# A change to a kernel

A Trainium2 kernel in raw Bass. Each change is traced through the code before it is run; then its result is given, and at the end why.

## The inputs

From the reference program:

~~~python
D_MODEL = 1024
BATCH = 1
SEQ = 256
DEPTH = 2
CHUNK = 64
N_META = 16
N_MIXERS = 2
EPS = 1e-6
GLA_HEADS = 4
GLA_KEY = D_MODEL // 2
GLA_DK = GLA_KEY // GLA_HEADS
GLA_DV = D_MODEL // GLA_HEADS
GLA_GATE_RANK = 16
GLA_TAU = 16.0
GLA_IN = 2 * GLA_KEY + 2 * D_MODEL
ATT_HEADS = 8
ATT_HEAD_DIM = D_MODEL // ATT_HEADS
KV_LATENT = 256
IDX_HEADS = 8
IDX_DIM = 64
TOPK_MAX = 256
Q_BLOCK = 128
DSA_IN = ATT_HEADS * ATT_HEAD_DIM + KV_LATENT + IDX_HEADS * IDX_DIM + IDX_DIM + IDX_HEADS
REL_BUCKETS = 32
REL_MAX_DIST = 128
D_FF = -(-(8 * D_MODEL) // (3 * 256)) * 256
N_GLA = (DEPTH + 1) // 2
N_DSA = DEPTH // 2
N_A = DEPTH // 2
N_B = DEPTH - N_A
LEFT_CHUNKS = 8
BAND = (LEFT_CHUNKS + 1) * CHUNK
PAD = LEFT_CHUNKS * CHUNK
D_RNN = D_MODEL
LRU_BLOCKS = 8
LRU_BW = D_RNN // LRU_BLOCKS
CONV_W = 4
LRU_C = 8.0
N_HEADS = 16
HEAD_DIM = D_MODEL // N_HEADS
MAX_REL = 2 * CHUNK
MIN_REL = -(CHUNK - 1)
NREL = MAX_REL - MIN_REL + 1
D_FF_2 = 4 * D_MODEL
def setup_inputs(seed=0):
    out = dict(first_inputs(seed))
    for name, value in second_inputs(seed + 1).items():
        if name != "x":
            out[name + "_2"] = value
    return out
def setup_inputs(seed=0):
    import zlib
    import numpy as np
    out = dict(_drawn_inputs(seed))
    spreads = {}
    factors = {'dsa_g_kv': 3.384,
     'a_b_gate_2': 8.0,
     'kv_norm_2': 4.582,
     'k_norm_2': 8.0,
     'b_norm_2': 8.0,
     'b_q_norm_2': 8.0,
     'b_rel_bias_2': 7.367}
    for name, (base, spread) in spreads.items():
        noise = np.random.default_rng([zlib.crc32(name.encode()), seed]).standard_normal(out[name].shape)
        drawn = base * np.exp(spread * noise) if base else spread * noise
        out[name] = __import__('jax').numpy.asarray(drawn.astype(out[name].dtype))
    for name, factor in factors.items():
        out[name] = (out[name] * factor).astype(out[name].dtype)
    return out
~~~

## The kernel

This version passes the check below. Parts that the changes do not touch are left out, as marked.

~~~python
from contextlib import ExitStack
import concourse.bass as bass
import numpy as np
from concourse import mybir
F32 = mybir.dt.float32
F32R = mybir.dt.float32r
BF16 = mybir.dt.bfloat16
ALU = mybir.AluOpType
ACT = mybir.ActivationFunctionType
AX = mybir.AxisListType
P = 128
D = 1024
KD = D // P
META = 16
SEQ = 256
T = META + SEQ
# ... lines 17 to 20 left out
GLA_HEADS, GLA_DK, GLA_DV, RANK = 4, 128, 256, 16
# ... lines 22 to 39 left out
LINE1 = 400
NEG_INADMISSIBLE = -1.0e38
NEG_TAKEN = -3.0e38
MASKED = -1.0e30
# ... lines 44 to 50 stand in the diff
          ("dsa_c", 3), ("dsa_qidx", 4), ("dsa_q", 4), ("uk", 2), ("uv", 2), ("dsa_q2nd", 4), ("dsa_out", 8),
          ("ffn1_in", 2 * FFT), ("ffn1_out", 3 * KD),
          ("lru_in", 18), ("lru_out", 8), ("mlp0_in", FF2T), ("mlp0_out", 4 * KD),
          ("k2", 8), ("q2", 8), ("v2", 8), ("o2", 8), ("mlp1_in", FF2T), ("mlp1_out", 4 * KD)]
LRU_IN = ["r0", "r1", "r2", "r3", "r4", "r5", "g0", "r6", "r7", "y0", "y1", "g1", "y2", "y3", "y4", "y5", "y6", "y7"]
LRU_BANK = {t: i for i, t in enumerate(t for t in LRU_IN if t[0] != "g")}
FIRST, UNITS = {}, 0
for _name, _n in PHASES:
    FIRST[_name] = UNITS
    UNITS += _n
MT_OF = [("k", 4), ("v", 8), ("q", 4), ("r", 8), ("gla_out", 8), ("ffn0_in", 44), ("ffn0_out", 8),
         ("dsa_c", 3), ("dsa_qidx", 4), ("dsa_q", 4), ("dsa_q2nd", 4), ("dsa_out", 8),
         ("ffn1_in", 44), ("ffn1_out", 8), ("lru_in", 16), ("lru_out", 8),
# ... lines 64 to 69 left out
COLS = {}
# ... lines 71 to 75 left out
    COLS[_name] = _c
    _c += _n
NCOLS = _c
# ... lines 79 to 105 left out
def skewed_biases(rel_bias, rel2):
# ... lines 107 to 109 left out
    bias2 = rel2[:, ::-1][:, at].transpose(1, 0, 2).copy()
# ... lines 111 to 119 left out
def build(nc, hT, weights, cols, w_a2, bias1_rows, bias2_rows, constants, outT):
    ctx = ExitStack()
    with ctx:
        def sb(name, shape, dt=F32):
# ... lines 124 to 130 stand in the diff
        h = sb("h", [P, KD, T])
        x_pad = sb("x_pad", [P, 32])
        x_hi_rows = sb("x_hi", [P, KD * ROW + 64], F32R)
        x_lo_rows = sb("x_lo", [P, KD * ROW + 64], F32R)
        x_pad_behind = sb("x_pad_behind", [P, 16])
        x_hi, x_lo = (Rows(tile, origin=-META) for tile in (x_hi_rows, x_lo_rows))
# ... lines 137 to 146 left out
        par = sb("par", [P, NCOLS])
# ... lines 148 to 176 left out
        dtot = get("dtot", [P, 4, len(CHUNKS)])
        k_tok = get("k_tok", [P, 2, GLA_HEADS * GLA_DK])
        v_tok = get("v_tok", [P, 2, D])
        S = get("S", [P, 2, GLA_HEADS, GLA_DV])
# ... lines 181 to 186 stand in the diff
        stack, get = region()
        gate_s = get("gate_s", [P, 2, T])
        up_s = get("up_s", [P, 2, T])
# ... lines 190 to 278 left out
        pa = [bank("pa0"), bank("pa1")]
        pt = bank("pt")
# ... lines 281 to 286 left out
        raw_loaded = [sem(f"raw_loaded{s}") for s in range(RING)]
        hi_ready = sem("hi_ready")
        lo_ready = sem("lo_ready")
        units_used = sem("units_used")
        acc_free = sem("acc_free")
        h_loaded = [sem(f"h_loaded{n}") for n in range(4)]
# ... lines 293 to 297 left out
        x_ready = sem("x_ready")
# ... lines 299 to 303 left out
        def s_(name):
            if name not in sems:
                sems[name] = sem(name)
            return sems[name]
# ... lines 308 to 312 left out
        def col(name, n=0):
            return par[:, COLS[name] + n:COLS[name] + n + 1]
        def dcol(name, n):
            return par[:, bass.ds(n + COLS[name], 1)]
        def tile_read(phase, n=0):
            return n + (MT[phase] + 1)
        NORMS = ["mix0", "ffn0", "mix1", "ffn1", "final", "mlp0", "att2", "mlp1"]
        NORM = {n: k for k, n in enumerate(NORMS)}
        XB = {"mix0": 0, "ffn0": 8, "mix1": 16, "ffn1": 24, "lru": 33, "mlp0": 42, "att2": 51, "mlp1": 60}
        block = ctx.enter_context(nc.Block())
# ... lines 323 to 335 stand in the diff
            sp.dma_start(con[:, :], constants).then_inc(in_loaded, 16)
            def reload_rings(first, stop):
                with sp.Fori(first, stop) as i:
                    for s in range(RING):
                        sp.wait_ge(lo_ready, i * RING + (s + 1 - RING))
                        sp.dma_start(w_raw[:, s, :], weights[bass.ds(i * RING + s, 1), :, :]
                                     .rearrange("a p n -> p (a n)")).then_inc(raw_loaded[s], 16)
            gate_units = [FIRST["lru_in"] + e for e, item in enumerate(LRU_IN) if item[0] == "g"]
            ring_a, ring_b = (gate_units[0] + RING) // RING, (gate_units[1] + RING) // RING + 1
            reload_rings(1, ring_a)
            for u in range(ring_a * RING, ring_b * RING):
                if u - RING in gate_units:
                    sp.wait_ge(units_used, u + 1 - RING)
                else:
                    sp.wait_ge(lo_ready, u + 1 - RING)
                sp.dma_start(w_raw[:, u % RING, :], weights[u, :, :]).then_inc(raw_loaded[u % RING], 16)
            reload_rings(ring_b, UNITS // RING)
            for u in range(UNITS // RING * RING, UNITS):
                sp.wait_ge(lo_ready, u + 1 - RING)
                sp.dma_start(w_raw[:, u % RING, :], weights[u, :, :]).then_inc(raw_loaded[u % RING], 16)
            for n0, n1 in ((0, 2), (2, 4), (4, 6), (6, 7), (7, 8)):
                sp.wait_ge(acc_free, tile_read("mlp1_out", n1 - 1))
                sp.dma_start(outT[:, n0:n1, :], h[:, n0:n1, META:T]).then_inc(s_("out_stored"), 16)
            sp.wait_ge(s_("out_stored"), 80)
        @block.gpsimd
        def _(pool):
            allt, xt = slice(0, T), slice(META, T)
            def add_squares(norm, tok):
                k = NORM[norm]
                two = norm == "final"
# ... lines 366 to 373 left out
                with pool.Fori(2, KD) as n:
# ... lines 375 to 377 left out
                        .then_inc(sq_added, 1)
                    if two:
                        pool.wait_ge(s_("sqg_ready"), n + 1)
# ... lines 381 to 386 stand in the diff
            for n in (2, 3):
                pool.wait_ge(sq_ready, n + 1)
                pool.wait_ge(sq_added, n - 1)
                pool.tensor_tensor(sqsum[:, :], sqsum[:, :], sq[:, n, :], ALU.add).then_inc(sq_added, 1)
            for c, (lo, hi) in enumerate(CHUNKS):
                pool.wait_ge(s_("osq_ready"), c + 1)
                pairs = o_sq[:, :, lo:hi].rearrange("p (g two) t -> p g two t", two=2)
                pool.tensor_tensor(o_sq2[:, :, lo:hi], pairs[:, :, 0, :], pairs[:, :, 1, :], ALU.add)\
                    .then_inc(s_("osq_added"), 1)
            add_squares("ffn0", allt)
            add_squares("mix1", allt)
# ... lines 398 to 403 left out
            for norm in ("ffn1", "final"):
                add_squares(norm, xt)
# ... lines 406 to 409 left out
            for i in range(LATE_SQUARES):
                pool.wait_ge(s_("sq2_hi_ready"), i + 1)
                pool.tensor_tensor(sq2_lo[:, i % 4, :], sq2[:, i % 4, :], sq2_hi[:, i % 4, :].bitcast(F32),
                                   ALU.subtract).then_inc(s_("sq2_lo_ready"), 1)
# ... lines 414 to 423 left out
        def _(act):
            def split_hi(u, slot, turns):
                act.wait_ge(raw_loaded[slot], 16 * (turns + 1))
                if not (isinstance(u, int) and u < RING):
                    act.wait_ge(units_used, u - RING + 1)
                nc.scalar.copy(w_hi[:, slot, :], w_raw[:, slot, :]).then_inc(hi_ready, 1)
# ... lines 430 to 436 left out
            def make_x(gain, n, tok, hi=x_hi):
                nc.scalar.activation(hi[:, n, tok], h[:, n, tok], ACT.Copy, scale=col(gain, n)).then_inc(xhi_ready, 1)
# ... lines 439 to 441 left out
            def square(n, tok, dyn=False):
                nn = bass.ds(n, 1) if dyn else slice(n, n + 1)
                nc.scalar.activation(sq[:, nn, tok], h[:, nn, tok], ACT.Square).then_inc(sq_ready, 1)
            def root(norm, tok):
                act.wait_ge(stat_ready, NORM[norm] + 1)
                nc.scalar.activation(std[:, tok], stat[:, 0:tok.stop - tok.start], ACT.Sqrt, bias=eps[:, 0:1], scale=1.0 / D)\
                    .then_inc(std_ready, 1)
            def residual(phase, kunits, gain, tok, hi=x_hi):
                for n in range(KD):
# ... lines 451 to 453 left out
                    square(n, tok)
                    if gain:
                        make_x(gain, n, tok, hi)
                    if gain == "final_a":
# ... lines 458 to 460 left out
            allt, xt = slice(0, T), slice(META, T)
            st = slice(0, SEQ)
            def split_next(*units):
                for u in units:
# ... lines 465 to 484 stand in the diff
            for n in range(4):
                act.wait_ge(s_("z_ready"), n + 1)
                nc.scalar.activation(zabs[:, n, :], z[:, n, :], ACT.Abs).then_inc(s_("zabs_ready"), 1)
            act.wait_ge(s_("act_awake"), 1)
            nc.scalar.activation(spl[:, :], par[:, COLS["lam"]:COLS["lam"] + 8], ACT.Abs).then_inc(s_("lam_abs"), 1)
            split_next(10)
# ... lines 491 to 494 left out
            split_next(11)
# ... lines 496 to 499 left out
            split_next(12, 13, 14)
# ... lines 501 to 509 left out
            for c, (lo, hi) in enumerate(CHUNKS):
# ... lines 511 to 517 left out
                nc.scalar.activation(o_T[:, :, lo:hi], o_ps, ACT.Copy, scale=GLA_DK ** -0.5).then_inc(s_("o_copied"), 1)
# ... lines 519 to 524 left out
            def lead_gated(n):
                act.wait_ge(s_("gated"), n + 1)
                nc.scalar.copy(ga_hi[:, n, allt], o_T[:, n, :]).then_inc(s_("ga_hi_ready"), 1)
# ... lines 528 to 537 left out
            def gated_mlp(layer, tok):
                norm = f"ffn{layer}"
# ... lines 540 to 586 left out
            for n in range(2):
                act.wait_ge(s_("cn_ready"), n + 1)
                nc.scalar.copy(c_hi[:, n, :], c_T[:, n, :]).then_inc(s_("chi_ready"), 1)
# ... lines 590 to 600 left out
            for i in range(8):
# ... lines 602 to 607 left out
                nc.scalar.copy(kh[:, i, :], acc[i % 4][:, 0:T]).then_inc(s_("kh_copied"), 1)
# ... lines 609 to 611 left out
            for g in range(6):
# ... lines 613 to 622 left out
                nc.scalar.copy(vh[0:n, b, k * 512:(k + 1) * 512], acc[g % 4][0:n, :]).then_inc(s_("vh_copied"), 1)
            nc.scalar.copy(ident_r[:, :], ident).then_inc(s_("ident_r_ready"), 1)
            for m in range(2):
                ahead("dsa_q2nd", m)
            for t in range(2 * ATT_HEADS + 4):
                if 2 <= t < 2 * ATT_HEADS + 2:
# ... lines 629 to 633 left out
                    nc.scalar.copy(pt1[:, k % 2, 0:n], trans1[k % 2][:, 0:n]).then_inc(s_("pt1_ready"), 1)
# ... lines 635 to 644 left out
                if t >= 4 and t % 2 == 0:
                    hd = t // 2 - 2
                    act.wait_ge(s_("pv1"), 2 * hd + 2)
                    nc.scalar.copy(at_hi[:, hd, :], acc[hd % 4][:, 0:SEQ]).then_inc(s_("at_hi_ready"), 1)
            residual("dsa_out", 1, "norm_ffn1", xt, xs_hi)
            gated_mlp(1, xt)
            def split_lru(*numbers):
                for k in numbers:
                    u = FIRST["lru_in"] + k
                    split_hi(u, u % RING, u // RING)
            def pass_gates(k):
                u = FIRST["lru_in"] + k
                act.wait_ge(raw_loaded[u % RING], 16 * (u // RING + 1))
                act.wait_ge(hi_ready, u)
                act.nop().then_inc(hi_ready, 1)
            split_lru(3)
            act.wait_ge(s_("sumg_ready"), 1)
            nc.scalar.activation(std[:, xt], pa[0][:, 0:SEQ], ACT.Sqrt, bias=eps[:, 3:4], scale=1.0 / D)\
                .then_inc(s_("std_lru"), 1)
            act.wait_ge(stat_ready, NORM["final"] + 1)
            nc.scalar.activation(std_final[:, xt], stat[:, 0:SEQ], ACT.Sqrt, bias=eps[:, 0:1], scale=1.0 / D)\
                .then_inc(std_ready, 1)
            def first_tap(n):
                act.wait_ge(acc_free, tile_read("lru_in", LRU_BANK[f"r{n}"]))
                nc.scalar.activation(cv[:, n % 2, 0, :], rec[:, n, 0:SEQ], ACT.Identity, scale=col("conv_w", n),
                                     bias=col("conv_b", n)).then_inc(s_("tap0_ready"), 1)
            def gate(n):
                if n % 4 < 3:
                    act.wait_ge(s_("gate_psum"), 3 * (n // 4) + n % 4 + 1)
                else:
                    act.wait_ge(units_used, FIRST["lru_in"] + LRU_IN.index(f"g{n // 4}") + 1)
# ... lines 676 to 693 left out
            def gelu(first, stop):
                act.wait_ge(acc_free, tile_read("lru_in", LRU_BANK[f"y{stop - 1}"]))
                nc.scalar.activation(gelu_s[:, first:stop, :], gate2[:, first:stop, :], ACT.Gelu_apprx_tanh)\
                    .then_inc(s_("gelu_ready"), 1)
            def lead_out(n):
                act.wait_ge(s_("lru_mid"), n + 1)
                nc.scalar.copy(lr_hi[:, n, :], b_s[:, n, :]).then_inc(s_("lr_hi_ready"), 1)
# ... lines 701 to 774 left out
            def square2(i, src):
# ... lines 776 to 781 left out
                nc.scalar.copy(sq2_hi[:, i % 4, :], sq2[:, i % 4, :]).then_inc(s_("sq2_hi_ready"), 1)
            for m in range(KD):
# ... lines 784 to 790 left out
                if m == 0:
                    nc.scalar.copy(hsel[:, :], con[:, C_HSEL:C_HSEL + 16 * KD + P]).then_inc(s_("hsel_ready"), 1)
                if m == 5:
                    nc.scalar.copy(hbrd[:, :], con[:, C_HBRD:C_HBRD + D]).then_inc(s_("hbrd_ready"), 1)
# ... lines 795 to 798 left out
            def query_unit(m):
                ahead("q2", m)
                if m == 1:
                    act.wait_ge(s_("k2rs_ready"), 1)
                    nc.scalar.copy(k2rs_hi[:, :], k2rs[:, :]).then_inc(s_("k2rs_hi_ready"), 1)
# ... lines 804 to 811 left out
            def attention_step(t, cast=None):
                if 3 <= t < HEADS2 + 3:
# ... lines 814 to 818 left out
                    nc.scalar.copy(pt2[:, k % 2, 0:c], pt[:, 0:c]).then_inc(s_("pt2_ready"), 1)
# ... lines 820 to 831 left out
                if t >= 5 and t % 2:
                    m = (t - 5) // 2
                    act.wait_ge(s_("pv2"), 2 * m + 2)
                    nc.scalar.copy(o2_hi[:, m, st], acc[2 + m % 2][:, 0:SEQ]).then_inc(s_("o2_hi_ready"), 1)
# ... lines 836 to 862 left out
        def _(pe):
            def unit(u, slot, out, xh, xl, tok, first, last, ntiles=TILES, k0=0, gate=None):
                pe.wait_ge(lo_ready, u + 1)
                for n in range(ntiles):
                    if gate is not None:
                        pe.wait_ge(gate[0], gate[1] + k0 + n + 1)
                    wh = w_hi[:, slot, n * P:(n + 1) * P]
                    wl = w_lo[:, slot, n * P:(n + 1) * P]
# ... lines 871 to 875 left out
            def four(phase, k, mt, stride, i, xh, xl, tok, gate=None, kunits=1, ktail=TILES, norm=None, norm_at=0,
                     first_x=None):
                n = tok.stop - tok.start
                for j in range(4):
                    m = mt + j + (4 * i if stride else 0)
                    if not (isinstance(m, int) and m < 4):
                        pe.wait_ge(acc_free, m - 3)
                    for c in range(kunits):
                        b = FIRST[phase] + k + kunits * j + c
                        u = b + stride * i if stride else b
                        hi, lo = first_x if first_x and j == 0 else (xh, xl)
                        unit(u, b % RING, acc[j][:, 0:n], hi, lo, tok, c == 0, c == kunits - 1,
                             ktail if c == kunits - 1 else TILES, TILES * c, gate if j == 0 else None)
                    if norm and j == norm_at:
                        sum_squares(*norm)
            def sum_squares(norm, tok):
                if norm == "final":
                    pe.wait_ge(s_("sqg_added"), KD - 1)
                    nc.tensor.matmul(pa[0][:, 0:SEQ], ones[:, :], sqg_sum[:, tok], start=True, stop=True)\
                        .then_inc(s_("sumg_ready"), 1)
                pe.wait_ge(sq_added, (KD - 1) * (NORM[norm] + 1))
                nc.tensor.matmul(stat[:, 0:tok.stop - tok.start], ones[:, :], sqsum[:, tok], start=True, stop=True)\
                    .then_inc(stat_ready, 1)
            def residual(phase, xh, xl, tok, kunits, ktail, gate):
                for i in range(2):
                    four(phase, 0, MT[phase], 4 * kunits, i, xh, xl, tok, gate, kunits, ktail)
            allt, xt = slice(0, T), slice(META, T)
            st = slice(0, SEQ)
            def wait_later(norm):
                pe.wait_ge(x_ready, XB[norm] + KD + 1)
            pe.wait_ge(setup, 5)
            def keep_warm(out, count):
# ... lines 908 to 926 stand in the diff
                unit(u, u % RING, acc[k % 4][:, 0:T], x_hi, x_lo, allt, True, True)
                if k == 0:
                    pe.wait_ge(s_("a1_ready"), 1)
# ... lines 930 to 933 left out
            def project_r(k):
                pe.wait_ge(acc_free, tile_read("r", k - 2) if k >= 2 else tile_read("q", k))
                u = FIRST["r"] + k
                unit(u, u % RING, acc[k % 2][:, 0:T], x_hi, x_lo, allt, True, True)
            def tile_products(u, n, out, xh, xl):
                wh = w_hi[:, u % RING, n * P:(n + 1) * P]
                wl = w_lo[:, u % RING, n * P:(n + 1) * P]
                nc.tensor.matmul(out, wh, xh[:, n, allt], start=n == 0, stop=False)
                nc.tensor.matmul(out, wh, xl[:, n, allt], start=False, stop=False)
                return nc.tensor.matmul(out, wl, xh[:, n, allt], start=False, stop=n == TILES - 1)
# ... lines 944 to 1012 left out
            pe.wait_ge(lo_ready, u + 1)
# ... lines 1014 to 1020 left out
            pe.wait_ge(lo_ready, u + 1)
# ... lines 1022 to 1032 left out
            pe.wait_ge(lo_ready, u + 2)
# ... lines 1034 to 1044 left out
            def gated_mlp(layer, tok):
                norm = f"ffn{layer}"
                xh, xl = (xs_hi, xs_lo) if layer else (x_hi, x_lo)
                four(f"{norm}_in", 0, MT[f"{norm}_in"], 4, 0, xh, xl, tok, (x_ready, XB[norm]), norm=(norm, tok))
                if layer:
                    wait_later(norm)
# ... lines 1051 to 1100 left out
            for i in range(8):
                k, j = i // 4, i % 4
                u = FIRST["uk"] + k
                if j == 0:
                    pe.wait_ge(lo_ready, u + 1)
# ... lines 1106 to 1109 left out
                for c in range(2):
                    wh = w_hi[:, u % RING, (2 * j + c) * P:(2 * j + c + 1) * P]
                    wl = w_lo[:, u % RING, (2 * j + c) * P:(2 * j + c + 1) * P]
# ... lines 1113 to 1122 left out
            for g in range(6):
                k, b = g // 3, g % 3
                u = FIRST["uv"] + k
                if b == 0:
                    pe.wait_ge(lo_ready, u + 1)
# ... lines 1128 to 1133 left out
                for c in range(2):
                    wh = w_hi[:, u % RING, 4 * c * P:4 * (c + 1) * P]
                    wl = w_lo[:, u % RING, 4 * c * P:4 * (c + 1) * P]
# ... lines 1137 to 1188 left out
            for t in range(2 * ATT_HEADS + 2):
# ... lines 1190 to 1197 left out
                for n in HEADS_OUT_AFTER_STEP.get(t, ()):
                    pe.wait_ge(s_("at_ready"), max(n + 1, 5))
                    if n == 0:
                        pe.wait_ge(lo_ready, FIRST["dsa_out"] + 2)
                    for j in range(2):
                        u = FIRST["dsa_out"] + j
                        out = acc[0][:, j * SEQ:(j + 1) * SEQ]
                        wh = w_hi[:, u % RING, n * P:(n + 1) * P]
                        wl = w_lo[:, u % RING, n * P:(n + 1) * P]
# ... lines 1207 to 1219 left out
            for e, item in enumerate(LRU_IN):
                u, k = FIRST["lru_in"] + e, int(item[1])
                if item[0] != "g":
                    b = LRU_BANK[item]
                    pe.wait_ge(acc_free, MT["lru_in"] + b - 3)
# ... lines 1225 to 1232 left out
                pe.wait_ge(lo_ready, u + 1)
# ... lines 1234 to 1248 left out
            def out_products(u, slot, j, m, k, first, last):
                out = acc[m // 2][:, m % 2 * SEQ:(m % 2 + 1) * SEQ]
                wh = w_hi[:, slot, j * P:(j + 1) * P]
                wl = w_lo[:, slot, j * P:(j + 1) * P]
# ... lines 1253 to 1255 left out
            for k in range(4):
                u = FIRST["lru_out"] + k
                pe.wait_ge(lo_ready, u + 1)
                pe.wait_ge(s_("lr_ready"), k + 1)
                for m in range(KD):
                    if k == 0 and m % 2 == 0:
                        pe.wait_ge(acc_free, tile_read("lru_in", LRU_BANK["y4"] + m // 2))
                    ins = out_products(u, u % RING, m, m, k, k == 0, False)
                ins.then_inc(units_used, 1)
            for pair in range(4):
                u = FIRST["lru_out"] + 4 + pair
                pe.wait_ge(lo_ready, u + 1)
# ... lines 1268 to 1272 left out
            def first_units(ph, norm):
                u = FIRST[ph]
                pe.wait_ge(acc_free, MT[ph] - 4)
                pe.wait_ge(lo_ready, u + 2)
                for k in range(TILES):
                    pe.wait_ge(x_ready, XB[norm] + k + 1)
                    for j in range(2):
                        wh = w_hi[:, (u + j) % RING, k * P:(k + 1) * P]
                        wl = w_lo[:, (u + j) % RING, k * P:(k + 1) * P]
# ... lines 1282 to 1290 left out
            def relu_mlp(layer, norm):
# ... lines 1292 to 1296 left out
                wait_later(norm)
# ... lines 1298 to 1342 left out
            def value_unit(k):
                u = FIRST["v2"] + k
                pe.wait_ge(lo_ready, u + 1)
# ... lines 1346 to 1349 left out
                for c in range(4):
                    n = 4 * (k % 2) + c
                    wh = w_hi[:, u % RING, 2 * c * P:2 * (c + 1) * P]
                    wl = w_lo[:, u % RING, 2 * c * P:2 * (c + 1) * P]
# ... lines 1354 to 1456 left out
            def output_pair(n):
                pe.wait_ge(s_("o2_ready"), n + 1)
                if n == 0:
                    pe.wait_ge(s_("v2_copied"), KD)
                    pe.wait_ge(lo_ready, FIRST["o2"] + 2)
                for j in range(2):
                    u = FIRST["o2"] + j
                    out = acc[0][:, j * SEQ:(j + 1) * SEQ]
                    wh = w_hi[:, u % RING, n * P:(n + 1) * P]
                    wl = w_lo[:, u % RING, n * P:(n + 1) * P]
                    nc.tensor.matmul(out, wh, o2_hi[:, n, st], start=(n == 0 and j == 0), stop=False)
                    nc.tensor.matmul(out, wh, o2_lo[:, n, st], start=False, stop=False)
                    ins = nc.tensor.matmul(out, wl, o2_hi[:, n, st], start=False, stop=(n == KD - 1 and j == 1))
# ... lines 1470 to 1483 left out
                unit(u, u % RING, acc[j][:, 0:SEQ], o2_hi, o2_lo, st, True, True)
            relu_mlp(1, "mlp1")
        @block.vector
# ... lines 1487 to 1493 stand in the diff
                b = FIRST[phase] + k + AHEAD
                if stride == 0:
                    if b < UNITS:
# ... lines 1497 to 1502 left out
            def scaled(out, bank_ap, tok):
                return V.tensor_tensor(out, bank_ap, rstd[:, tok], ALU.mult).then_inc(acc_free, 1)
            def make_x_lo(gain, n, tok, first, hi=x_hi, lo=x_lo):
                dve.wait_ge(xhi_ready, first + n + 1)
                V.scalar_tensor_tensor(out=lo[:, n, tok], in0=h[:, n, tok], scalar=col(gain, n),
                                       in1=hi[:, n, tok].bitcast(F32), op0=ALU.mult, op1=ALU.subtract)\
                    .then_inc(x_ready, 1)
                if hi is xs_hi and n == KD - 1:
                    dve.wait_ge(xhi_ready, first + KD + 1)
                    V.scalar_tensor_tensor(out=xl_lo[:, n, tok], in0=h[:, n, tok], scalar=col(gain, n),
                                           in1=xl_hi[:, n, tok].bitcast(F32), op0=ALU.mult, op1=ALU.subtract)\
                        .then_inc(x_ready, 1)
            def inverse(norm, tok):
                dve.wait_ge(std_ready, NORM[norm] + 1)
                V.reciprocal(rstd[:, tok], std[:, tok]).then_inc(rstd_ready, 1)
                dve.wait_ge(rstd_ready, NORM[norm] + 1)
            def residual(phase, kunits, gain, norm, tok, hi=x_hi, lo=x_lo):
                n_tok = tok.stop - tok.start
                for n in range(KD):
# ... lines 1522 to 1526 left out
                    if gain:
                        make_x_lo(gain, n, tok, XB[norm], hi, lo)
            allt, xt = slice(0, T), slice(META, T)
# ... lines 1530 to 1533 left out
            V.memset(eps[:, 3:4], EPS * EPS).then_inc(setup, 1)
            V.memset(ones[:, :], 1.0).then_inc(setup, 1)
            V.memset(keep[:, :, :], 1.0).then_inc(s_("keep_set"), 1)
            dve.wait_ge(s_("keep_set"), 1)
# ... lines 1538 to 1565 stand in the diff
            for k in range(4):
                unit_done("k", k)
                scaled(k_T[:, k, :], acc[k][:, 0:T], allt)
                if k:
                    ahead("k", k)
            for k in range(8):
                unit_done("v", k)
                scaled(v_T[:, k, :], acc[k % 4][:, 0:T], allt)
# ... lines 1574 to 1578 left out
                elif k == 3:
                    dve.wait_ge(s_("ln_ready"), 1)
                    own_wait(dve, V.scalar_tensor_tensor(out=z[:, :, :], in0=z[:, :, :], scalar=0.0,
                                                         in1=zabs[:, :, :], op0=ALU.min, op1=ALU.subtract))
                    dve.wait_ge(s_("keep_set"), 1 + len(CHUNKS))
                elif k == 4:
# ... lines 1585 to 1593 left out
                elif k == 7:
                    dve.wait_ge(s_("kdec_ready"), 1)
                    V.tensor_tensor(k_T[:, :, :], k_T[:, :, :], ez[:, :, :], ALU.mult).then_inc(s_("kdec_done"), 1)
# ... lines 1597 to 1605 left out
            def add_state(c):
# ... lines 1607 to 1610 left out
                for g in range(GLA_HEADS):
# ... lines 1612 to 1616 left out
                    else:
                        V.scalar_tensor_tensor(out=S[:, c % 2, g, :], in0=S[:, 1 - c % 2, g, :],
                                               scalar=dtot[:, g, c:c + 1], in1=ps,
                                               op0=ALU.mult, op1=ALU.add).then_inc(s_("S_new"), 1)
# ... lines 1621 to 1632 left out
            own_wait(dve, V.tensor_scalar(coef[:, :], par[:, COLS["lam"]:COLS["lam"] + 8], -1.0, 0.0, ALU.mult, ALU.max))
            dve.wait_ge(s_("spl_ready"), 1)
            own_wait(dve, V.tensor_tensor(coef[:, :], coef[:, :], spl[:, :], ALU.add))
            own_wait(dve, V.tensor_scalar(coef[:, :], coef[:, :], -LRU_C, None, ALU.mult))
            own_wait(dve, V.tensor_scalar(coef_half[:, :], coef[:, :], -0.5, None, ALU.mult))
# ... lines 1638 to 1645 left out
            def gate_output(n):
                dve.wait_ge(s_("silu_r"), n + 1)
                V.scalar_tensor_tensor(out=o_T[:, n, :], in0=o_T[:, n, :], scalar=col("g_out", n), in1=r_T[:, n, :],
                                       op0=ALU.mult, op1=ALU.mult).then_inc(s_("output_gated"), 1)
# ... lines 1650 to 1652 left out
            def apply_scale(n):
                dve.wait_ge(s_("ors_spread"), n // 2 + 1)
                dve.wait_ge(s_("output_gated"), n + 1)
                V.tensor_tensor(o_T[:, n, :], o_T[:, n, :], spread_bank[n // 2][:, 0:T], ALU.mult).then_inc(s_("gated"), 1)
# ... lines 1657 to 1733 left out
            for k in range(3):
# ... lines 1735 to 1737 left out
                else:
                    V.tensor_tensor(kidx[0:IDX_DIM, :], acc[k][0:IDX_DIM, 0:T], rstd[0:IDX_DIM, :], ALU.mult)\
                        .then_inc(s_("kidx_ready"), 1)
                    V.tensor_tensor(widx_T[64:64 + IDX_HEADS, :], acc[k][64:64 + IDX_HEADS, META:T],
                                    rstd[64:64 + IDX_HEADS, xt], ALU.mult).then_inc(acc_free, 1)
                if k:
                    ahead("dsa_c", k)
            for k in range(4):
# ... lines 1746 to 1748 left out
                if k == 1:
                    dve.wait_ge(s_("cstd_ready"), 1)
                    own_wait(dve, V.reciprocal(std[:, :], std[:, :]))
                    for n in range(2):
                        V.scalar_tensor_tensor(out=c_T[:, n, :], in0=c_T[:, n, :], scalar=col("g_kv", n),
                                               in1=std[:, :], op0=ALU.mult, op1=ALU.mult).then_inc(s_("cn_ready"), 1)
            dve.wait_ge(s_("widx_psum"), 1)
            V.tensor_scalar(widx[:, :, :], pt[:, 0:2 * IDX_HEADS].rearrange("p (q h) -> p q h", q=2),
                            IDX_HEADS ** -0.5, None, ALU.mult).then_inc(s_("widx_done"), 1)
# ... lines 1758 to 1776 left out
            def take_top(qt, rounds):
                n = T if qt else T - P
                sc = score[:, qt, 0:n]
                for r in rounds:
# ... lines 1781 to 1786 left out
                    if r == TOPK // 8 - 1:
                        V.tensor_scalar(mask1[:, qt, 0:n], sc, 0.5 * (NEG_TAKEN + NEG_INADMISSIBLE), MASKED,
                                        ALU.is_gt, ALU.mult).then_inc(s_("mask1_ready"), 1)
            def logit_scaled(out, bank_ap):
                V.scalar_tensor_tensor(out=out, in0=bank_ap, scalar=float(P) ** -0.5, in1=rstd[:, xt],
                                       op0=ALU.mult, op1=ALU.mult).then_inc(acc_free, 1)
# ... lines 1793 to 1826 left out
            for t in range(2 * ATT_HEADS + 1):
# ... lines 1828 to 1845 left out
                if t:
# ... lines 1847 to 1849 left out
                    V.tensor_scalar(pn1[:, k % 2, 0:nk], pe1[:, k % 2, 0:nk], ri1[:, k:k + 1], None, ALU.mult)\
# ... lines 1851 to 1865 left out
            gated_mlp(1, xt)
            def split_lru(*numbers):
                for k in numbers:
                    u = FIRST["lru_in"] + k
                    split_lo(u, u % RING)
            def pass_gates(k):
                dve.wait_ge(hi_ready, FIRST["lru_in"] + k + 1)
                dve.wait_ge(lo_ready, FIRST["lru_in"] + k)
                dve.nop().then_inc(lo_ready, 1)
            split_lru(3)
            own_wait(dve, V.memset(rec[:, :, 0:3], 0.0))
            dve.wait_ge(s_("std_lru"), 1)
            own_wait(dve, V.reciprocal(rstd[:, xt], std[:, xt]))
            def evict(item):
                n, b = int(item[1]), LRU_BANK[item]
                unit_done("lru_in", LRU_IN.index(item))
                out = rec[:, n, 3:SEQ + 3] if item[0] == "r" else gate2[:, n, :]
                scaled(out, acc[b % 4][:, 0:SEQ], xt)
            def tap(k, n):
                if k == 1:
                    dve.wait_ge(acc_free, tile_read("lru_in", LRU_BANK[f"r{n}"]))
# ... lines 1887 to 1890 left out
                V.scalar_tensor_tensor(out=out, in0=rec[:, n, k:k + SEQ], scalar=col("conv_w", n + 8 * k),
                                       in1=cv[:, n % 2, (k - 1) % 2, :], op0=ALU.mult, op1=ALU.add)\
# ... lines 1893 to 1897 left out
            def normalise(*tiles):
                for n in tiles:
                    V.scalar_tensor_tensor(out=h[:, n, xt], in0=h[:, n, xt], scalar=col("norm_final", n),
                                           in1=rstd_final[:, xt], op0=ALU.mult, op1=ALU.mult).then_inc(s_("final_h"), 1)
            def gate_input(half):
# ... lines 1903 to 1905 left out
                V.tensor_tensor(b_s[:, q, :], gsig[:, q, SEQ:2 * SEQ], xc[:, q, :], ALU.mult).then_inc(s_("ix"), 1)
# ... lines 1907 to 1913 left out
            def drive(half):
# ... lines 1915 to 1917 left out
                V.tensor_tensor(b_s[:, q, :], b_s[:, q, :], t_s[:, q, :], ALU.mult).then_inc(s_("driven"), 1)
            def source(n):
                dve.wait_ge(s_("driven"), n // 4 + 1)
                dve.wait_ge(s_("a_ready"), n + 1)
                V.scalar_tensor_tensor(out=b_s[:, n, :], in0=a_s[:, n, :], scalar=1.0, in1=b_s[:, n, :],
                                       op0=ALU.add, op1=ALU.mult).then_inc(s_("sourced"), 1)
# ... lines 1924 to 1927 left out
            def gate_recurrence(n):
                dve.wait_ge(s_("scanned"), n + 1)
                dve.wait_ge(s_("gelu_ready"), 1 if n < 4 else 2)
                V.tensor_tensor(b_s[:, n, :], t_s[:, n, :], gelu_s[:, n, :], ALU.mult).then_inc(s_("lru_mid"), 1)
# ... lines 1932 to 2048 left out
            def relu_mlp(layer, norm):
                base = FF2T * layer
                ph = f"mlp{layer}_in"
                def trail(n, j):
                    dve.wait_ge(s_("m_hi_ready"), n + (base + 1))
                    V.tensor_tensor(m_lo[:, bass.ds(n, 1), :], y2_s[:, j % 2:j % 2 + 1, :],
                                    m_hi[:, bass.ds(n, 1), :].bitcast(F32), ALU.subtract).then_inc(s_("m_ready"), 1)
                def turn(i):
                    for j in range(4):
                        unit_done(ph, j, 4, i)
                        V.scalar_tensor_tensor(out=y_s[:, j % 2, :], in0=acc[j][:, 0:SEQ], scalar=0.0, in1=rstd[:, xt],
                                               op0=ALU.max, op1=ALU.mult).then_inc(acc_free, 1)
# ... lines 2061 to 2074 left out
            own_wait(dve, V.tensor_tensor(gkq[:, :], col("k_norm"), col("q_norm"), ALU.mult))
# ... lines 2076 to 2088 left out
            def scale_key(m):
                dve.wait_ge(s_("k2rs_spread"), m + 1)
                V.scalar_tensor_tensor(out=k2[:, m, :], in0=k2[:, m, :], scalar=gkq[:, 0:1], in1=pa[m % 2][:, 0:SEQ],
                                       op0=ALU.mult, op1=ALU.mult).then_inc(s_("k2n_ready"), 1)
# ... lines 2093 to 2165 left out
def pack(w):
    k, m = w.shape
    return w.reshape(k // P, P, m // P, P).transpose(2, 0, 1, 3)
def units(tiles):
    n = tiles.shape[0] // TILES
    return tiles.reshape(n, TILES, P, P).transpose(0, 2, 1, 3).reshape(n, P, TILES * P)
def weight_stream(inp):
    out = np.zeros((UNITS, P, TILES * P), np.float32)
    def put(phase, tiles):
        flat = tiles.reshape(-1, P, P)
        u = units(flat)
        out[FIRST[phase]:FIRST[phase] + len(u)] = u
    def padded(w, cols):
        p = np.zeros((w.shape[0], cols), np.float32)
        p[:, :w.shape[1]] = w
        return p
    g = inp["gla_w_in"][0]
    put("q", pack(g[:, 0:512]))
# ... lines 2184 to 2190 stand in the diff
        both = np.stack([w[:FFT], w[FFT:]], axis=1)
        put(f"ffn{layer}_in", both)
        w = pack(inp["ffn_w_out"][layer])
        full = np.zeros((KD, 3 * TILES, P, P), np.float32)
# ... lines 2195 to 2198 left out
    small = np.concatenate([d[:, s1:s2], padded(d[:, s3:], P)], axis=1)
    put("dsa_c", pack(small))
    put("dsa_qidx", pack(d[:, s2:s3]))
    put("dsa_q", pack(d[:, 0:s1])[0:4])
    put("dsa_q2nd", pack(d[:, 0:s1])[4:])
    put("uk", inp["dsa_w_uk"][0].reshape(2 * ATT_HEADS, P, P))
    put("uv", inp["dsa_w_uv"][0].reshape(2, 4, 2, P, P).transpose(0, 2, 1, 3, 4))
    put("dsa_out", pack(inp["dsa_w_out"][0]))
    w = pack(inp["a_w_in_2"][0])
    gates = inp["a_w_gate_2"][0].reshape(8, P, 2, P).transpose(0, 2, 1, 3).reshape(2, TILES, P, P)
    put("lru_in", np.stack([gates[int(t[1])] if t[0] == "g" else w[int(t[1]) + (KD if t[0] == "r" else 0)]
# ... lines 2210 to 2224 left out
    def put(name, v):
        v = np.asarray(v).reshape(-1, P).T
        c[:, COLS[name]:COLS[name] + v.shape[1]] = v
# ... lines 2228 to 2248 left out
    inp = {k: np.asarray(v) for k, v in inputs.items()}
# ... lines 2250 to 2275 left out
~~~

## The check

Each version is built for the chip and then run in the instruction-level simulator with its race detector on. The run must end, and the outputs must be finite and agree with the reference within bounds. A version can fail by a data race, a semaphore race, a deadlock, NaN or inf, wrong values, a read of memory that it has not written, or a refusal by the build. The simulator fills memory that was never written with NaN and refuses most reads of bytes that still belong to an earlier tile.

## Change 1, to the kernel above

~~~diff
--- before.py
+++ after.py
@@ -44,7 +44,7 @@
 NO_LOGIT = 3.0e38
 TILES = 8
 RING = 4
-WARM_UP = 14
+WARM_UP = 7
 AHEAD = 3
 PHASES = [("a1", 1), ("k", 4), ("v", 8), ("q", 4), ("r", 8), ("gla_out", 8),
           ("ffn0_in", 2 * FFT), ("ffn0_out", 3 * KD),
@@ -124,7 +124,6 @@
             return ctx.enter_context(nc.sbuf_tensor(name, shape, dt))
         def sem(name):
             return ctx.enter_context(nc.semaphore(name))
-        HALF = TILES // 2 * P
         w_raw = sb("w_raw", [P, RING, TILES * P])
         w_hi = sb("w_hi", [P, RING, TILES * P], F32R)
         w_lo = sb("w_lo", [P, RING, TILES * P], F32R)
@@ -181,6 +180,8 @@
         o_T = get("o_T", [P, KD, T])
         o_sq = get("o_sq", [P, KD, T])
         o_sq2 = z
+        a1_raw = o_T[:, 0, 0:TILES * RANK].rearrange("p (n r) -> p n r", r=RANK)
+        a1_w = o_sq[:, :, 0:P]
         o_std = get("o_std", [P, T])
         o_rs = get("o_rs", [P, T])
         stack.close()
@@ -323,13 +324,13 @@
         @block.sync
         def _(sp):
             sp.dma_start(par[:, :], cols).then_inc(s_("par_loaded"), 16)
-            sp.dma_start(w_raw[:, 0, 0:HALF], weights[0, :, 0:HALF]).then_inc(s_("first_raw"), 16)
+            sp.dma_start(o_T[:, 0, 0:TILES * RANK], weights[0, :, 0:TILES * RANK]).then_inc(raw_loaded[0], 16)
             for quarter in range(4):
                 n = slice(2 * quarter, 2 * quarter + 2)
                 sp.dma_start(h[:, n, :], hT[:, n, :]).then_inc(h_loaded[quarter], 16)
-                if quarter == 0:
-                    sp.dma_start(w_raw[:, 0, HALF:], weights[0, :, HALF:]).then_inc(raw_loaded[0], 16)
-            for u in range(1, RING):
+                if quarter == 1:
+                    sp.dma_start(w_raw[:, 1, :], weights[1, :, :]).then_inc(raw_loaded[1], 16)
+            for u in range(2, RING):
                 sp.dma_start(w_raw[:, u, :], weights[u, :, :]).then_inc(raw_loaded[u], 16)
             sp.wait_ge(s_("a2_cleared"), 1)
             sp.dma_start(a2[0:RANK, :], w_a2).then_inc(in_loaded, 16)
@@ -381,6 +382,7 @@
                         pool.wait_ge(s_("sqg_added"), n - 1)
                         pool.tensor_tensor(flat(sqg_sum[:, tok]), sqg[:, bass.ds(n, 1), tok], flat(sqg_sum[:, tok]),
                                            ALU.add).then_inc(s_("sqg_added"), 1)
+            pool.memset(a1_w, 0.0).then_inc(s_("a1_cleared"), 1)
             pool.memset(a2[:, :], 0.0).then_inc(s_("a2_cleared"), 1)
             pool.wait_ge(sq_ready, 2)
             pool.tensor_tensor(sqsum[:, :], sq[:, 0, :], sq[:, 1, :], ALU.add).then_inc(sq_added, 1)
@@ -465,20 +467,19 @@
                     split_hi(u, u % RING, u // RING)
             act.wait_ge(setup, 1)
             nc.scalar.copy(spl[:, 0:1], eps[:, 0:1]).then_inc(s_("act_awake"), 1)
-            act.wait_ge(s_("first_raw"), 16)
-            nc.scalar.copy(w_hi[:, 0, 0:HALF], w_raw[:, 0, 0:HALF]).then_inc(s_("first_hi"), 1)
             act.wait_ge(s_("par_loaded"), 16)
             act.wait_ge(setup, 5)
             for n in range(KD):
                 act.wait_ge(h_loaded[n // 2], 16)
                 make_x("norm_mix0", n, allt)
-                if n == 1:
-                    act.wait_ge(raw_loaded[0], 16)
-                    nc.scalar.copy(w_hi[:, 0, HALF:], w_raw[:, 0, HALF:]).then_inc(hi_ready, 1)
-            for u in (1, 2):
-                split_next(u)
-                for n in range(4 * u - 4, 4 * u):
-                    square(n, allt)
+                if n == 3:
+                    for early in range(3):
+                        square(early, allt)
+                    split_next(1)
+            square(3, allt)
+            split_next(2)
+            for n in range(4, KD):
+                square(n, allt)
             split_next(3, 4)
             root("mix0", allt)
             split_next(5, 6, 7, 8, 9)
@@ -908,19 +909,14 @@
                 for _ in range(count):
                     nc.tensor.matmul(out[:, 0:P], ones[:, :], ones[:, :], start=True, stop=True)
             keep_warm(pt, WARM_UP)
+            pe.wait_ge(lo_ready, 1)
             for n in range(TILES):
-                if n == 0:
-                    pe.wait_ge(s_("first_lo"), 1)
-                elif n == TILES // 2:
-                    pe.wait_ge(lo_ready, 1)
-                pe.wait_ge(x_ready, n + 1)
-                wh = w_hi[:, 0, n * P:(n + 1) * P]
-                wl = w_lo[:, 0, n * P:(n + 1) * P]
-                nc.tensor.matmul(pa[0][:, 0:T], wh, x_hi[:, n, allt], start=(n == 0), stop=False)
-                nc.tensor.matmul(pa[0][:, 0:T], wh, x_lo[:, n, allt], start=False, stop=False)
-                ins = nc.tensor.matmul(pa[0][:, 0:T], wl, x_hi[:, n, allt], start=False, stop=(n == TILES - 1))
+                pe.wait_ge(h_loaded[n // 2], 16)
+                ins = nc.tensor.matmul(pa[0][:, 0:T], a1_w[:, n, :], h[:, n, :], start=(n == 0), stop=(n == TILES - 1))
+                if n == 3:
+                    keep_warm(pt, 3)
             ins.then_inc(units_used, 1)
-            four("k", 0, 0, 0, 0, x_hi, x_lo, allt, norm=("mix0", allt), norm_at=1)
+            four("k", 0, 0, 0, 0, x_hi, x_lo, allt, (x_ready, 0), norm=("mix0", allt), norm_at=1)
             for k in range(8):
                 u = FIRST["v"] + k
                 pe.wait_ge(acc_free, MT["v"] + k - 3)
@@ -1487,7 +1483,7 @@
         def _(dve):
             V = nc.vector
             def split_lo(u, slot):
-                dve.wait_ge(hi_ready, u + 1)
+                dve.wait_ge(hi_ready, u)
                 V.tensor_tensor(w_lo[:, slot, :], w_raw[:, slot, :], w_hi[:, slot, :].bitcast(F32), ALU.subtract)\
                     .then_inc(lo_ready, 1)
             def ahead(phase, k, stride=0, i=0):
@@ -1538,28 +1534,27 @@
             for lo, hi in CHUNKS:
                 V.memset(keep[:, :, lo:lo + 1], 0.0).then_inc(s_("keep_set"), 1)
             dve.wait_ge(s_("par_loaded"), 16)
+            dve.wait_ge(raw_loaded[0], 16)
+            dve.wait_ge(s_("a1_cleared"), 1)
+            gain = par[:, COLS["norm_mix0"]:COLS["norm_mix0"] + KD].rearrange("p (n a) -> p n a", a=1)
+            V.tensor_tensor(a1_w[:, :, 0:RANK], a1_raw, gain.to_broadcast([P, KD, RANK]), ALU.mult).then_inc(lo_ready, 1)
             own_wait(dve, V.tensor_tensor(par[:, COLS["final_a"]:COLS["final_a"] + 8],
                                           par[:, COLS["norm_final"]:COLS["norm_final"] + 8],
                                           par[:, COLS["a_norm"]:COLS["a_norm"] + 8], ALU.mult))
             def split_next(*units):
                 for u in units:
                     split_lo(u, u % RING)
-            dve.wait_ge(s_("first_hi"), 1)
-            V.tensor_tensor(w_lo[:, 0, 0:HALF], w_raw[:, 0, 0:HALF], w_hi[:, 0, 0:HALF].bitcast(F32), ALU.subtract)                .then_inc(s_("first_lo"), 1)
             for n in range(KD):
                 make_x_lo("norm_mix0", n, allt, 0)
-                if n == 2:
-                    dve.wait_ge(hi_ready, 1)
-                    V.tensor_tensor(w_lo[:, 0, HALF:], w_raw[:, 0, HALF:], w_hi[:, 0, HALF:].bitcast(F32),
-                                    ALU.subtract).then_inc(lo_ready, 1)
-            split_next(1, 2)
+                if n == 3:
+                    split_next(1)
+            split_next(2)
             dve.wait_ge(sq_ready, 8)
             own_wait(dve, V.tensor_tensor(sq[:, 4:6, :], sq[:, 4:6, :], sq[:, 6:8, :], ALU.add))
             own_wait(dve, V.tensor_tensor(sq[:, 4, :], sq[:, 4, :], sq[:, 5, :], ALU.add))
-            split_next(3)
             dve.wait_ge(sq_added, 3)
             V.tensor_tensor(sqsum[:, :], sqsum[:, :], sq[:, 4, :], ALU.add).then_inc(sq_added, KD - 4)
-            split_next(4)
+            split_next(3, 4)
             inverse("mix0", allt)
             unit_done("a1", 0)
             V.tensor_tensor(a1_T[:, :], pa[0][:, 0:T], rstd[:, :], ALU.mult).then_inc(s_("a1_ready"), 1)
@@ -2184,7 +2179,7 @@
     put("k", pack(g[:, 512:1024]))
     put("v", pack(g[:, 1024:2048]))
     put("r", pack(g[:, 2048:3072]))
-    put("a1", pack(padded(inp["gla_w_a1"][0], P)))
+    out[FIRST["a1"], :, :TILES * RANK] = inp["gla_w_a1"][0].reshape(TILES, P, RANK).transpose(1, 0, 2).reshape(P, -1)
     put("gla_out", pack(inp["gla_w_out"][0]))
     for layer in range(2):
         w = pack(inp["ffn_w_in"][layer])
~~~

### Trace

1. Hunks in order.
 - `WARM_UP` goes from 14 to 7.
 - `HALF` goes.
 - `a1_raw` aliases `o_T[:, 0, 0:128]` and `a1_w` aliases `o_sq[:, :, 0:128]`.
 - SP loads 128 columns of unit 0 into `o_T` on `raw_loaded[0]`. `first_raw` goes, and unit 1 is loaded after the second `h` quarter.
 - Pool clears `a1_w` (`a1_cleared`).
 - ACT no longer copies unit 0 into `w_hi`, so `first_hi` and one `hi_ready` increment go. Squares and unit 1 are reordered.
 - PE computes a1 from `a1_w` and `h` into `pa[0]`, with three warm matmuls on `pt`. `four("k")` gains the gate `(x_ready, 0)`.
 - DVE `split_lo` waits `hi_ready >= u` instead of `u + 1`.
 - DVE scales `a1_raw` by the gain into `a1_w` and increments `lo_ready`. Split 3 moves.
 - The host packs a1 as 128 contiguous columns.

2. New bytes: who writes `a1_w` before PE reads it? Pool's `pool.memset(a1_w, 0.0).then_inc(s_("a1_cleared"), 1)` covers all 8 × 128 columns. DVE then waits `a1_cleared` 1, `par_loaded` 16 and `raw_loaded[0]` 16, and writes columns 0:16 of each of the 8 blocks. PE waits `lo_ready` 1, which that write increments. Clear, write and read are chained, and every column read was written.

3. Shapes. `a1_raw` is [P, 8, 16] from 128 floats. The gain is [P, 8, 1], broadcast to [P, 8, 16]. The host's `reshape(TILES, P, RANK).transpose(1, 0, 2)` puts row n·128+p, rank r at partition p, column 16n+r, which matches `"p (n r) -> p n r"`. Multiplying the weight by the gain instead of h gives the same product, so the values agree.

4. The matmul. The stationary operand is `a1_w[:, n, :]`, [128, 128] fp32; the moving operand is `h[:, n, :]`, 272 fp32 columns; the output is 1088 bytes of one bank. Both operands are in SBUF. `keep_warm(pt, 3)` at n = 3 uses `start=True` on `pt`. Can it clear the open group's bits in `pa[0]`? The Trainium skill's PSUM page states that a first matmul clears bits only in its own 2 KiB bank, and `pt` is a separate `bank("pt")`. The a1 sum survives.

5. PE's `h_loaded[n // 2]` waits are 16 each, for n = 0..7, one per quarter DMA. `h` is only read here. The old loop also waited `x_ready` 1..8. The first k tile now waits through the gate: `pe.wait_ge(gate[0], gate[1] + k0 + n + 1)` gives 1..8 for j = 0. Tiles j = 1..3 follow on the same queue, so the removed waits are replaced.

6. ACT and DVE start-up. ACT makes x 0..3, then squares 0, 1, 2, splits unit 1 (`hi_ready` 1), makes x 4..7, squares 3, splits unit 2, squares 4..7. DVE makes x_lo 0..3, then `split_lo(1)` waits `hi_ready` 1, which ACT has queued with no dependence on DVE. Its remaining x_lo follow, then `split_lo(2)` at `hi_ready` 2. `sq_ready` 8 is then reached. Pool takes squares 0..3 in order, and `sq_added` 3 is met. No cycle appears.

7. Units 3 and 4. PE's `norm_at=1` needs units 1 and 2 and `sq_added` 7, and all precede `split_next(3, 4)` on DVE. Unit 4 reuses slot 0: SP waits `lo_ready` 1 for i = 1, s = 0 (4 + 0 + 1 − 4), then loads, bringing `raw_loaded[0]` to 32. ACT's `split_hi(4)` wants 16·2 = 32 and `units_used` 1. Those waits are satisfiable.

8. Do all `hi_ready` users follow the new offset? Before, units 0..u−1 left `hi_ready` at u. Now unit 0 contributes nothing: the printed increments are `split_hi` and the nop in `pass_gates`, and no new line increments `hi_ready`. After units 1..u−1 the count is u−1. `split_lo` was shifted to `u`, so the ordinary path agrees: after unit u the count is u. `lo_ready` keeps its old count because DVE's a1 product supplies the increment for unit 0.

9. The two `pass_gates` functions appear in no hunk. ACT has `act.wait_ge(hi_ready, u)` then `act.nop().then_inc(hi_ready, 1)`. DVE has `dve.wait_ge(hi_ready, FIRST["lru_in"] + k + 1)`. `FIRST["lru_in"]`: 1+4+8+4+8+8 = 33; ffn0 adds 44+24 to reach 101; the DSA phases add 3+4+4+2+2+4+8 = 27 to reach 128; ffn1 adds 68 to reach 196. `g0` is entry 6, so u = 202.

10. ACT reaches the gate having split units 1..201, so `hi_ready` = 201, and waits for 202. The next increment can only come from ACT, behind this wait on the same in-order queue. The wait is never met. DVE would want 203, where even a passed nop would leave 202. `lo_ready` stays at 202 at best, PE stops at `pe.wait_ge(lo_ready, u + 1)` = 203, and SP's reloads stop later on.

11. Could a left-out line rescue it? The calls to `pass_gates` are left out. An ACT order with unit 203 split ahead of the gate would raise the count to 202, but DVE's counts in unit order and the nop's own "all earlier units" wait show that the gate is meant in sequence. In the old code that wait was exactly equal to the number of prior units, so there was no spare count.

12. Late reuse of `o_T` and `o_sq` as GLA outputs: the a1 reads precede `units_used` 1, on which unit 4's split and the rest of the k, v and r chain depend. No overlap is visible in the printed lines.

13. Ranking. The start-up rewrite holds: the data chains in steps 2 to 7 close. The certain fault is the count that lost one increment while `pass_gates` kept the old thresholds. The forecast is that the run reaches lru_in and ACT waits for ever at unit 202, whether the build or the simulator reports it.

Verdict before the run: it deadlocks (chance of passing: 4 in 100).

### Result

The version deadlocked.

~~~text
DeadlockException: Deadlock detected!
simulate(): machine quiescent with 9 timeline(s) still parked — deadlock:
  Core 0: ACT waits for an instruction of its own.
  The program has branches, so an instruction said to be still to come may never run.
  Core 0: ACT is stuck at I-1386 (EventSemaphore, just before kernel.py:670): hi_ready (Sem104) is 201 and must be >= 202. ACT I-1386 (EventSemaphore, just before kernel.py:670) would add 1, but ACT is stuck at it; 131 more instructions would add to it.
  Core 0: DVE is stuck at I-11247 (TensorScalarPtr, kernel.py:1886): tap0_ready (Sem186) is 1 and must be >= 2. ACT I-1388 (Activation, kernel.py:670) would add 1, but comes 1 instruction after I-1386, where ACT is stuck; 6 more instructions would add to it.
  Core 0: PL is stuck at I-316 (TensorTensor, kernel.py:370): sq_ready (Sem114) is 40 and must be >= 50. ACT I-1535 (Activation, kernel.py:446) would add 1, but comes 100 instructions after I-1386, where ACT is stuck; 23 more instructions would add to it.
  Core 0: PE is stuck at I-6188 (EventSemaphore, just before kernel.py:1240): lo_ready (Sem105) is 202 and must be >= 203. DVE I-11254 (EventSemaphore, just before kernel.py:1886) would add 1, but comes 3 instructions after I-11247, where DVE is stuck; 131 more instructions would add to it.
  Core 0: SP is stuck at I-114 (DMACopy, kernel
~~~

## Trying a fix

Steps 9 and 10 found it: ACT waits for `hi_ready` 202 at count 201, unit 202 being `g0`; PE's `lo_ready` 202 against 203 follows. Both `pass_gates` need the one-lower offset of `split_lo`; restoring a dummy increment would instead undo that shift.

~~~diff
--- before.py
+++ after.py
@@ -657,5 +657,5 @@
                 u = FIRST["lru_in"] + k
                 act.wait_ge(raw_loaded[u % RING], 16 * (u // RING + 1))
-                act.wait_ge(hi_ready, u)
+                act.wait_ge(hi_ready, u - 1)
                 act.nop().then_inc(hi_ready, 1)
             split_lru(3)
@@ -1865,5 +1865,5 @@
                     split_lo(u, u % RING)
             def pass_gates(k):
-                dve.wait_ge(hi_ready, FIRST["lru_in"] + k + 1)
+                dve.wait_ge(hi_ready, FIRST["lru_in"] + k)
                 dve.wait_ge(lo_ready, FIRST["lru_in"] + k)
                 dve.nop().then_inc(lo_ready, 1)
~~~

ACT reaches `g0` with 201 and now waits for 201; its nop makes 202, which DVE then wants. Every later split and the second gate keep the same offset, and `lo_ready` is unchanged. No instruction, byte or increment is added. The remaining risk is a `hi_ready` threshold in a left-out line, or a fault in the phases after lru_in that the deadlock hid. The first phases already ran through, so the risk is small. Chance of passing: 91 in 100.

The patched version passed the check.

The run confirms that the two shifted thresholds clear the deadlock and that no later fault shows in the simulator; the patched version was not run on a chip. The patch cures the fault: each wait again asks for the true count, with no order added and nothing of the change given up. Neither of the two lines was tested without the other. The printed code shows no other `hi_ready` wait to mend.

## Why change 1 failed

The deciding rule comes from the code: a wait cannot be met by an increment queued behind it on the same in-order engine. Before the change, the copy of unit 0's second half into `w_hi` supplied the increment that made the gate's wait exactly equal to the count. A chip would hang as well; the Trainium skill's page on debugging hangs lists unsatisfiable semaphore waits as a cause.

The trace in hindsight. Steps 8 to 10 decided it and hold. One phrase of step 6 is too strong: ACT's first `hi_ready` increment is not free of DVE, because ACT first passes `act.wait_ge(setup, 5)` and DVE's memsets increment `setup`. Those memsets stand ahead of the x_lo work in DVE's queue, so no cycle follows.

Steps 10 and 11 rested on left-out calls of `pass_gates`; the message settles that ACT meets `g0` with no later unit split. DVE in fact parks earlier, on `tap0_ready`, which step 10's conditional "DVE would want 203" does not contradict. Step 12's chain also rests partly on left-out lines. The patched version keeps the start-up rewrite and passes, which supports steps 2 to 7 in the simulator.

To carry over. When a change removes one increment from a semaphore that counts units, recheck every wait on that semaphore, including those in distant phases such as `pass_gates` that no hunk touches, against the new count.
